# A change to a kernel

A Trainium2 kernel in raw Bass. Each change is traced through the code before it is run; then its result is given, and at the end why.

## The inputs

From the reference program:

~~~python
D_MODEL = 1024
BATCH = 1
SEQ = 256
DEPTH = 2
CHUNK = 64
HEAD_DIM = 64
N_HEADS_ATTN = 8
N_IDX_HEADS = 4
IDX_DIM = 64
TOPK_MAX = 256
Q_BLOCK = 64
N_HEADS_RET = 4
N_HEADS_MLSTM = 4
CONV_WIDTH = 4
ROPE_THETA = 10000.0
N_EXPERTS = 16
N_GROUPS = 4
EXPERTS_PER_GROUP = N_EXPERTS // N_GROUPS
TOP_K_EXPERTS = 2
D_FF_EXPERT = 256
LN_EPS = 1e-5
MIX_ATTN = N_HEADS_ATTN * HEAD_DIM
MIX_RET = N_HEADS_RET * HEAD_DIM
MIX_MLSTM = N_HEADS_MLSTM * HEAD_DIM
D_MIX = MIX_ATTN + MIX_RET + MIX_MLSTM
DEEPNORM_ALPHA = (2.0 * DEPTH) ** 0.25
DEEPNORM_BETA = (8.0 * DEPTH) ** -0.25
SPLIT_SIZES = (
    MIX_ATTN, MIX_ATTN, MIX_ATTN,
    N_IDX_HEADS * IDX_DIM, IDX_DIM, N_IDX_HEADS,
    MIX_RET, MIX_RET, MIX_RET, MIX_RET,
    MIX_MLSTM, MIX_MLSTM, MIX_MLSTM, MIX_MLSTM,
    N_HEADS_MLSTM, N_HEADS_MLSTM,
)
IN_PROJ_WIDTH = sum(SPLIT_SIZES)
SPLIT_OFFSETS = tuple(int(v) for v in np.cumsum((0,) + SPLIT_SIZES)[:-1])
SPLIT_POINTS = SPLIT_OFFSETS[1:]
BLOCK = 128
def setup_inputs(seed=0):
    out = dict(first_inputs(seed))
    for name, value in second_inputs(seed + 1).items():
        if name != "x":
            out[name + "_2"] = value
    return out
def setup_inputs(seed=0):
    import zlib
    import numpy as np
    out = dict(_drawn_inputs(seed))
    spreads = {}
    factors = {'i_bias': 64.0,
     'conv_b': 4.193,
     'lam_k1_2': 5.04,
     'lam_q2_2': 3.417,
     'lam_k2_2': 3.135,
     'gmlp_ln_b_2': 5.255,
     'swa_sinks_2': 4.212,
     'g_ple_gate_2': 4.403}
    for name, (base, spread) in spreads.items():
        noise = np.random.default_rng([zlib.crc32(name.encode()), seed]).standard_normal(out[name].shape)
        drawn = base * np.exp(spread * noise) if base else spread * noise
        out[name] = __import__('jax').numpy.asarray(drawn.astype(out[name].dtype))
    for name, factor in factors.items():
        out[name] = (out[name] * factor).astype(out[name].dtype)
    return out
~~~

## The kernel

This version passes the check below. Parts that the changes do not touch are left out, as marked.

~~~python
from contextlib import ExitStack
import concourse.bass as bass
# ... lines 3 to 8 stand in the diff
AX = mybir.AxisListType
P = 128
D = 1024
SEQ = 256
TT = SEQ // P
KT = D // P
DEPTH = 2
HD = 64
HALF = HD // 2
N = 512
# ... lines 19 to 33 left out
NR = 4
NE = 16
NG = 4
EG = NE // NG
FE = 256
ADA = 6 * D // N
CONV = 4
# ... lines 41 to 46 left out
DFF = 2816
NF = DFF // FE
PLE = 256
# ... lines 50 to 52 left out
GS = 4
GW_MAX = 520
ARENA = 15400
SMALL = 640
DS = 2
ORDER = (
# ... lines 59 to 62 left out
ORDER_D = ([f"dn{e}" for e in range(NE)], [f"dn{e}" for e in range(NF)] + ["up"])
DMAS = ({f"ada{c}": 1 for c in range(ADA)} | {f"gu{e}": 2 for e in range(NE)},
# ... lines 65 to 107 left out
class Done:
    def __init__(self, sem, known):
        self.sem, self.known = sem, known
        self.block, self.l, self.n = None, None, 0
        self.marks, self.per, self.stride, self.first = {}, [0, 0], {}, 0
# ... lines 113 to 116 left out
        self.block, self.l, self.n = block, l, 0
    def end(self):
        self.per[self.block] = self.n
    def loop(self, name, n):
        self.inner, self.inner_n, self.inner_from = name, n, self.n
    def loop_end(self):
        step = self.n - self.inner_from
# ... lines 124 to 126 left out
    def step(self, name=None):
        self.n += 1
        if name is not None:
            self.also(name)
        return 1
    def also(self, name):
        assert (self.block, name) not in self.marks, name
        self.marks[self.block, name] = (self.n, self.inner)
# ... lines 135 to 137 left out
    def before(self, by):
# ... lines 139 to 145 left out
    def at(self, by, name, i=None):
        if not self.known:
            return 1
        n, inner = self.known["marks"][by.block, name]
        if by.block is None:
            return n
        v = by.l * self.known["per"][by.block] + (self.base(by.block) + n)
        return v if inner is None else v + i * self.known["stride"][inner]
    def counted(self):
        return {"marks": self.marks, "per": self.per, "stride": self.stride, "first": self.first}
class Ring:
    def __init__(self, sems, slots, orders, dmas):
        self.sems, self.slot, self.count, self.per = sems, {}, {}, []
        for b, order in enumerate(orders):
            total = [0] * slots
            for c, name in enumerate(order):
                s = c % slots
                total[s] += 16 * dmas[b].get(name, 1)
                self.slot[b, name], self.count[b, name] = s, total[s]
            self.per.append(total)
    def sem(self, by, name):
        return self.sems[self.slot[by.block, name]]
    def level(self, by, name, more=0):
        b, s = by.block, self.slot[by.block, name]
        first = DEPTH * self.per[0][s] if b else 0
        return by.l * self.per[b][s] + (first + self.count[b, name]) + more
def program(nc, ins, out, known):
    ctx = ExitStack()
# ... lines 174 to 187 stand in the diff
        rows = sb("rows", [P, 2, D])
        gb = sb("gb", [P, D])
        ones = sb("ones", [P, N])
        zeros = sb("zeros", [P, P])
        cosf = sb("cosf", [P, TT, HD])
        sinf = sb("sinf", [P, TT, HD])
# ... lines 194 to 213 stand in the diff
                a = a.rearrange("p (a b) -> p a b", a=shape[0])
            elif len(shape) == 3:
                a = a.rearrange("p (a b c) -> p a b c", a=shape[0], b=shape[1])
            return a
        s_used = [0]
        def sc(n):
            a = small[:, s_used[0]:s_used[0] + n]
            s_used[0] += n
            assert s_used[0] <= SMALL
            return a
        psum = ctx.enter_context(nc.psum_tensor("psum", [P, 8, N], F32))
        tensor_done, vector_done, scalar_done = sem("tensor_done"), sem("vector_done"), sem("scalar_done")
        g_landed = [sem(f"g_landed{i}") for i in range(GS)]
        d_landed = [sem(f"d_landed{i}") for i in range(DS)]
        start_loaded, params_loaded, rows_loaded = sem("start_loaded"), sem("params_loaded"), sem("rows_loaded")
        const_loaded, stored, waited = sem("const_loaded"), sem("stored"), sem("waited")
        known = known or {}
        T = Done(tensor_done, known.get("T"))
        V = Done(vector_done, known.get("V"))
        A = Done(scalar_done, known.get("A"))
        S = Done(None, known.get("S"))
        G = Ring(g_landed, GS, ORDER, DMAS)
        DN = Ring(d_landed, DS, ORDER_D, ({}, {}))
        def gslot(block, name):
# ... lines 238 to 243 stand in the diff
        def rows_count(by):
            b = by.block
            return by.l * (16 * ROWS[b]) + (16 * ROWS[b] + (DEPTH * 16 * ROWS[0] if b else 0))
        bank_of, on_bank = {}, {}
        turn = [0]
        def take(name, reader, bank=None, pair=False):
            if bank is None:
                bank = turn[0] + (turn[0] % 2 if pair else 0)
                bank %= 6
                turn[0] = (bank + (2 if pair else 1)) % 6
            banks = (bank, bank + 1) if pair else (bank,)
            for last in dict.fromkeys(on_bank[b] for b in banks if b in on_bank):
                pe.wait_ge(last[0].sem, last[0].at(T, *last[1:]))
                if pair:
                    pe.sem_inc(waited)
            for b in banks:
                on_bank[b] = (reader, ("read", name))
            bank_of[T.block, name] = (bank, pair)
            return psum[:, bank:bank + 2, :] if pair else psum[:, bank, :]
        def bank(E, name):
            b, pair = bank_of[E.block, name]
            return psum[:, b:b + 2, :] if pair else psum[:, b, :]
# ... lines 266 to 276 stand in the diff
        wT = roped.rearrange("p a n -> p (a n)")[:, 768:1536].rearrange("p (a n) -> p a n", a=2)
        hn = rel.rearrange("p a n -> p (a n)")[:, 0:N].rearrange("p (h d) -> p h d", h=8)
        sq = rel.rearrange("p a n -> p (a n)")[:, N:2 * N].rearrange("p (h d) -> p h d", h=8)
        acc = tmp
        grow = ex.rearrange("p a n -> p (a n)").rearrange("p (r n) -> p r n", r=6)
        restart()
        qT2, kT2, at2 = buf(3, SEQ), buf(3, SEQ), buf(2, SEQ)
# ... lines 284 to 297 stand in the diff
        st, agg, rstd = sc(12), sc(2 * TT), sc(2 * TT)
        hs, hv = sc(8), sc(8)
        gcol, den = sc(16), sc(NR)
        ibias, fbias = sc(1), sc(1)
        scores, biased, bmask, onehot, sel, gate = (sc(TT * NE) for _ in range(6))
# ... lines 303 to 310 left out
        block = ctx.enter_context(nc.Block())
# ... lines 312 to 320 left out
        def transposed_x(tag, src, reader):
            for g in range(KT // 2):
                ps = take((tag, g), reader)
# ... lines 324 to 328 left out
        def token_product(ps, t, w, n):
            for k in range(KT):
# ... lines 331 to 363 stand in the diff
                    pe.wait_ge(on_bank[b][0].sem, on_bank[b][0].at(T, *on_bank[b][1:]))
                    pe.sem_inc(waited)
                    del on_bank[b]
# ... lines 367 to 378 stand in the diff
                    e = 1 + j
                    before = (("hid", "loop", j - 1, 1), i) if j else (("hid", "loop", 3, 1), i - 1)
# ... lines 381 to 402 stand in the diff
                ps = take((tag, "S", s), V, pair=True)
                scores_of(ps, s).then_inc(tensor_done, T.step((tag, "S", s)))
            for s in range(min(2, n)):
                score_step(s)
            for s in range(n):
                pe.wait_ge(probs_src(s)[0].sem, probs_src(s)[0].at(T, *probs_src(s)[1:]))
                ps = take((tag, "PT", s), A)
# ... lines 410 to 421 left out
        def pe_first(l):
# ... lines 423 to 425 left out
            pe.wait_ge(vector_done, V.before(T))
            pe.wait_ge(scalar_done, A.before(T))
# ... lines 428 to 460 left out
                last.then_inc(tensor_done, T.step((name, "T", t)))
# ... lines 462 to 553 left out
            def ml_scores(h):
# ... lines 555 to 557 left out
                nc.tensor.matmul(ps[:, 0:SEQ], crows[0:NR, 4 + h, :], grow[0:NR, 3, :], start=True, stop=True).then_inc(tensor_done, T.step(("ml", "M", h)))
                ps = take(("ml", "S", h), V)
                transposed_scores(ps, qkT, h).then_inc(tensor_done, T.step(("ml", "S", h)))
# ... lines 561 to 563 left out
            for h in range(NR):
# ... lines 565 to 570 left out
                nc.tensor.matmul(o1[:, c:c + HD + 1], sT[:, h % 2, SEQ:384], mv[:, 1, h, :], start=False, stop=True).then_inc(tensor_done, T.step(("ml", "PV", h)))
# ... lines 572 to 575 left out
            pe.wait_ge(vector_done, V.at(T, "o_cat"))
            transposed_x("oT", o_cat, A)
            pe.wait_ge(scalar_done, A.at(T, ("oTc", KT // 2 - 1)))
            for h in range(2):
                pe.wait_ge(G.sem(T, f"wo{h}"), G.level(T, f"wo{h}"))
                for t in range(TT):
                    ps = take(("wo", t, h), V)
                    token_product(ps, t, gslot(0, f"wo{h}"), N).then_inc(tensor_done, T.step(("wo", t, h)))
            ada_columns("modf", range(6, 10), 7)
            ada_rows(2, 10)
# ... lines 586 to 599 stand in the diff
        def pe_second(l):
            T.begin(1, l)
            on_bank.clear()
            turn[0] = 0
            pe.wait_ge(vector_done, V.before(T))
            pe.wait_ge(scalar_done, A.before(T))
            pe.wait_ge(params_loaded, params_count(T))
            ps = take("gains", V)
# ... lines 608 to 620 left out
            pe.wait_ge(vector_done, V.at(T, ("hT", KT // 2 - 1)))
            def features(name, blocks):
                pe.wait_ge(G.sem(T, name), G.level(T, name))
# ... lines 624 to 682 left out
            pe_attention("win", WIN, win_scores, lambda s: (sm2[:, s % 2, :], 2 * TT), win_values,
                         lambda s: (A, ("win", "exp", s)), pT2,
                         {0: (("win", "O", 0), V, 6), WG: (("win", "O", 1), V, 7)})
            pe.wait_ge(vector_done, V.at(T, "o_cat"))
            transposed_x("oT", o_cat, A)
            pe.wait_ge(scalar_done, A.at(T, ("oTc", KT // 2 - 1)))
            for h in range(2):
                pe.wait_ge(G.sem(T, f"wo{h}"), G.level(T, f"wo{h}"))
                for t in range(TT):
                    ps = take(("wo", t, h), A)
# ... lines 693 to 703 stand in the diff
                for h in range(2):
                    ps = take(("e", t, h), A)
                    for k in range(PLE // P):
                        last = nc.tensor.matmul(ps, pTT[:, k, t * P:(t + 1) * P], dslot(1, "up")[:, k, h * N:(h + 1) * N],
                                                start=k == 0, stop=k == PLE // P - 1)
                    last.then_inc(tensor_done, T.step(("e", t, h)))
            pe.wait_ge(vector_done, V.at(T, ("xn", "ple")))
            transposed_x("xT3", o_cat, V)
            pe.wait_ge(vector_done, V.at(T, ("hT3", KT // 2 - 1)))
            for h in range(2):
                pe.wait_ge(G.sem(T, f"pg{h}"), G.level(T, f"pg{h}"))
                for t in range(TT):
                    ps = take(("pg", t, h), A)
                    token_product(ps, t, gslot(1, f"pg{h}"), N).then_inc(tensor_done, T.step(("pg", t, h)))
            T.end()
        @block.tensor
        def _(pe):
            pe.wait_ge(start_loaded, 16 * 8)
            nc.tensor.transpose(psum[:, 0, 0:KT], c8, ident[0:KT, 0:KT]).then_inc(tensor_done, T.step("c"))
# ... lines 723 to 730 left out
        def tt(o, a, b, op):
            return nc.vector.tensor_tensor(o, a, b, op)
# ... lines 733 to 782 left out
        def layer_norm(name):
# ... lines 784 to 795 left out
            for t in range(TT):
                ts(x[:, t, :], x[:, t, :], agg[:, 2 * t:2 * t + 1], rstd[:, TT + t:TT + t + 1], ALU.subtract, ALU.mult).then_inc(vector_done, V.step())
# ... lines 798 to 802 left out
        def modulated(tag, name, shift, scale):
            for g in range(KT // 2):
                dve.wait_ge(tensor_done, T.at(V, (tag, g)))
                ps = bank(V, (tag, g))
                for f in range(2):
                    k = 2 * g + f
# ... lines 809 to 835 stand in the diff
            dve.wait_ge(tensor_done, T.before(V))
            for c in range(4):
# ... lines 838 to 852 left out
                    dve.wait_ge(tensor_done, T.at(V, (slots[i - 3][0], "T", slots[i - 3][1])))
# ... lines 854 to 862 left out
            def top_k(t):
# ... lines 864 to 866 left out
                for h in range(NI):
                    prev = cblock[:, C1["vis"] + t * SEQ:C1["vis"] + t * SEQ + nk] if h == 0 else w
# ... lines 869 to 959 left out
            nc.vector.tensor_copy(gcol, ps[:, 0:16]).then_inc(vector_done, V.step(("read", "gcol")))
# ... lines 961 to 998 left out
            tt(hflat, hflat, mo, ALU.mult).then_inc(vector_done, V.step())
            dve.wait_ge(vector_done, V.now())
            head_norm("ml", 8, True)
            nc.vector.tensor_copy(o_cat[:, :, 768:1024], sq.rearrange("p (t h) d -> p t (h d)", t=TT)).then_inc(vector_done, V.step("o_cat"))
# ... lines 1003 to 1025 left out
            nc.vector.tensor_copy(mod[2], ps[:, 0:KT]).then_inc(vector_done, V.step())
            dve.wait_ge(vector_done, V.now())
            ts(mod[3], ps[:, KT:2 * KT], 1.0, None, ALU.add).then_inc(vector_done, V.step(("read", "modf")))
# ... lines 1029 to 1035 stand in the diff
            dve.wait_ge(vector_done, V.now())
            b4, pr = v3(biased, EG), v3(pairs, 6)
            tt(pr[:, :, 0:2], b4[:, :, 0:2], b4[:, :, 2:4], ALU.add).then_inc(vector_done, V.step())
# ... lines 1039 to 1082 left out
                dve.wait_ge(tensor_done, T.at(V, ("dn0", NE - 1) if t == 0 else ("dn1", NE - 1)))
# ... lines 1084 to 1116 left out
        def dve_second(l):
# ... lines 1118 to 1136 left out
            nc.vector.tensor_copy(gcols, ps[:, 0:3 * KT + GG]).then_inc(vector_done, V.step(("read", "gains")))
# ... lines 1138 to 1217 left out
            for s, (t, g) in enumerate(WIN):
# ... lines 1219 to 1223 left out
                for h in range(2):
                    stt(sm2[:, s % 2, h * SEQ:(h + 1) * SEQ], wd, -SWA_SLOPES[h * WG + g] / wscale, ps[:, h, 0:SEQ], ALU.mult, ALU.add).then_inc(vector_done, V.step(("read", ("win", "S", s)) if h else None))
                    dve.wait_ge(vector_done, V.now())
                vmax(nm2, sm2[:, s % 2, :].rearrange("p (h k) -> p h k", h=2)).then_inc(vector_done, V.step())
# ... lines 1228 to 1232 left out
                tt(dsum[:, c:c + WG + 1:WG], sk, msink, ALU.subtract).then_inc(vector_done, V.step())
# ... lines 1234 to 1236 left out
            def win_out(t):
# ... lines 1238 to 1242 left out
                dve.wait_ge(tensor_done, T.at(V, ("win", "PV", (t + 1) * WG - 1)))
                tt(o_cat[:, t, 640:1024].rearrange("p (h d) -> p h d", h=WH), bank(V, ("win", "O", t))[:, 0:WH * HD].rearrange("p (h d) -> p h d", h=WH), over(rinv[:, WH:2 * WH], WH, HD), ALU.mult).then_inc(vector_done, V.step(("read", ("win", "O", t))))
                dve.wait_ge(vector_done, V.now())
# ... lines 1246 to 1254 stand in the diff
            pre_norm("ple")
            gained("xT3", "hT3", 2 * KT)
            for h in range(2):
                for t in range(TT):
                    dve.wait_ge(scalar_done, A.at(V, ("sig", t, h)))
                    o = y2[:, t, h * N:(h + 1) * N]
# ... lines 1261 to 1267 left out
        def _(dve):
# ... lines 1269 to 1272 left out
            nc.vector.memset(cin, 0.0).then_inc(vector_done, V.step())
            dve.wait_ge(vector_done, V.now())
            nc.vector.memset(mv, 1.0).then_inc(vector_done, V.step())
# ... lines 1276 to 1305 left out
            tt(cact[:, :], cact[:, :], psum[:, 0, 0:KT], ALU.mult).then_inc(vector_done, V.step())
# ... lines 1307 to 1316 left out
                dve_second(l)
        def activate(o, a, f, **k):
# ... lines 1319 to 1343 stand in the diff
            act.wait_ge(scalar_done, A.now())
        def act_first(l):
            A.begin(0, l)
            act.wait_ge(vector_done, V.before(A))
            act.wait_ge(tensor_done, T.before(A))
            def rows_T(name, dst, blocks):
                for t in range(TT):
                    act.wait_ge(tensor_done, T.at(A, (name, "T", t)))
                    ps = bank(A, (name, "T", t))
                    copy(dst[:, 0:blocks, t * P:(t + 1) * P], ps[:, 0:blocks * P].rearrange("p (b n) -> p b n", b=blocks)).then_inc(scalar_done, A.step((name, "Tc", t)))
# ... lines 1354 to 1356 left out
            def relu(t):
# ... lines 1358 to 1362 left out
                for h in range(2):
                    activate(rel[:, 2 * h:2 * h + 2, 0:nk], ps[:, h, :].rearrange("p (i k) -> p i k", i=2)[:, :, 0:nk], ACT.Relu).then_inc(scalar_done, A.step(("rel", t) if h else None))
# ... lines 1365 to 1369 left out
            for t in range(TT):
                act.wait_ge(tensor_done, T.at(A, ("av", t)))
                ps = bank(A, ("av", t))
                copy(av[:, t, :], ps).then_inc(scalar_done, A.step(("av", t)))
# ... lines 1374 to 1408 left out
            activate(grow[0:NR, 5, :], grow[0:NR, 4, :], ACT.Exp, scale=-1.0).then_inc(scalar_done, A.step("erow"))
            act.wait_ge(scalar_done, A.now())
            for s, (t, i) in enumerate(ATT):
                nk = (t + 1) * P
                act.wait_ge(vector_done, V.at(A, ("att", "max", s)))
                for h in range(2):
                    o = sm[:, s % 2, h * nk:(h + 1) * nk]
                    c = t * NA + 2 * i + h
                    activate(o, o, ACT.Exp, bias=ngm[:, 2 * (s % 2) + h:2 * (s % 2) + h + 1], accum_out=rsum[:, c:c + 1]).then_inc(scalar_done, A.step(("att", "exp", s) if h else None))
# ... lines 1418 to 1423 left out
                copy(pT[:, s % 2, 0:n], ps[:, 0:n]).then_inc(scalar_done, A.step(("att", "pT", s)))
# ... lines 1425 to 1427 left out
            for h in range(NR):
                act.wait_ge(vector_done, V.at(A, ("ml", "arg", h)))
                activate(wT[:, h % 2, :], wT[:, h % 2, :], ACT.Exp).then_inc(scalar_done, A.step(("ml", "exp", h)))
                act.wait_ge(scalar_done, A.now())
            root_of("ml", hv)
            for g in range(KT // 2):
                act.wait_ge(tensor_done, T.at(A, ("oT", g)))
                ps = bank(A, ("oT", g))
                copy(hT[:, 2 * g:2 * g + 2, :].rearrange("p f n -> p (f n)"), ps).then_inc(scalar_done, A.step(("oTc", g)))
# ... lines 1437 to 1447 stand in the diff
            A.end()
        def sum_squares(name, src):
            for t in range(TT):
                activate(junk, src[:, t, :], ACT.Square, accum_out=agg[:, t:t + 1]).then_inc(scalar_done, A.step((name, "ss") if t else None))
                act.wait_ge(scalar_done, A.now())
            root_of(name, rstd[:, 0:TT])
        def act_second(l):
            A.begin(1, l)
            act.wait_ge(vector_done, V.before(A))
            act.wait_ge(tensor_done, T.before(A))
            act.wait_ge(vector_done, V.at(A, "lsum"))
            activate(lsum, lsum, ACT.Exp).then_inc(scalar_done, A.step("lexp"))
# ... lines 1460 to 1463 left out
            copy(wsT.rearrange("p g n -> p (g n)"), ps).then_inc(scalar_done, A.step("wsT"))
# ... lines 1465 to 1468 left out
            copy(pTT.rearrange("p k n -> p (k n)"), ps).then_inc(scalar_done, A.step("pT"))
            act.wait_ge(scalar_done, A.now())
            A.also(("read", "p"))
            def features(name, dst, blocks):
                for b in range(0, blocks, 2):
# ... lines 1474 to 1476 left out
                    copy(dst[:, b:b + n, :].rearrange("p f n -> p (f n)"), ps[:, 0:n * SEQ]).then_inc(scalar_done, A.step((name, "c", b // 2)))
# ... lines 1478 to 1500 left out
            def diff_exp(s):
                act.wait_ge(vector_done, V.at(A, ("diff", "max", s)))
                for c in range(2):
                    o = sm2[:, s % 2, c * SEQ:(c + 1) * SEQ]
                    k = 2 * (s % 2) + c
                    activate(o, o, ACT.Exp, bias=ngm[:, k:k + 1], scale=DQK ** -0.5, accum_out=rsum[:, k:k + 1]).then_inc(scalar_done, A.step(("diff", "exp", s) if c else None))
# ... lines 1507 to 1512 left out
            for t in range(TT):
                act.wait_ge(vector_done, V.at(A, ("diff", "var", t)))
                activate(hv[:, 0:DH], hv[:, 0:DH], ACT.Sqrt).then_inc(scalar_done, A.step(("diff", "sqrt", t)))
                act.wait_ge(scalar_done, A.now())
            for s, (t, g) in enumerate(WIN):
                act.wait_ge(vector_done, V.at(A, ("win", "max", s)))
                for h in range(2):
                    o = sm2[:, s % 2, h * SEQ:(h + 1) * SEQ]
                    k, c = 2 * (s % 2) + h, t * NA + h * WG + g
                    activate(o, o, ACT.Exp, bias=ngm[:, k:k + 1], scale=HD ** -0.5, accum_out=rsum[:, c:c + 1]).then_inc(scalar_done, A.step(("win", "exp", s) if h else None))
                    act.wait_ge(scalar_done, A.now())
                if g == WG - 1:
                    d = dsum[:, t * WH:(t + 1) * WH]
                    activate(d, d, ACT.Exp).then_inc(scalar_done, A.step(("win", "sink", t)))
                    act.wait_ge(scalar_done, A.now())
                probs_T("win", s, 2 * SEQ)
            for g in range(KT // 2):
                act.wait_ge(tensor_done, T.at(A, ("oT", g)))
                ps = bank(A, ("oT", g))
# ... lines 1532 to 1537 stand in the diff
                    ps = bank(A, ("wo", t, h))
                    copy(y2[:, t, h * N:(h + 1) * N], ps).then_inc(scalar_done, A.step(("read", ("wo", t, h))))
                    act.wait_ge(scalar_done, A.now())
# ... lines 1541 to 1546 stand in the diff
                act.wait_ge(tensor_done, T.at(A, ("dn0", NF - 1) if t == 0 else ("dn1", NF - 1)))
                for h in range(2):
                    copy(y2[:, t, h * N:(h + 1) * N], psum[:, 4 + 2 * t + h, :]).then_inc(scalar_done, A.step(("read", ("acc", 2 * t + h))))
                    act.wait_ge(scalar_done, A.now())
            sum_squares(("post", "ffn"), y2)
            for t in range(TT):
                for h in range(2):
                    act.wait_ge(tensor_done, T.at(A, ("e", t, h)))
                    ps = bank(A, ("e", t, h))
                    copy((e2 if t == 0 else e2b)[:, h * N:(h + 1) * N], ps).then_inc(scalar_done, A.step(("read", ("e", t, h))))
# ... lines 1557 to 1559 left out
            for h in range(2):
                for t in range(TT):
                    act.wait_ge(tensor_done, T.at(A, ("pg", t, h)))
                    ps = bank(A, ("pg", t, h))
                    activate(y2[:, t, h * N:(h + 1) * N], ps, ACT.Sigmoid).then_inc(scalar_done, A.step(("sig", t, h)))
# ... lines 1565 to 1570 left out
        def _(a):
            act.wait_ge(tensor_done, T.at(A, "c"))
            activate(cact[:, :], psum[:, 0, 0:KT], ACT.Sigmoid).then_inc(scalar_done, A.step("sigc"))
# ... lines 1574 to 1586 left out
        def experts_load(ne, gu_src, dn_src, freed_g, freed_d):
            n = NIT[ne]
            b = S.block
            def one(e, number, wait_g, wait_d):
                if wait_g is not None:
                    sp.wait_ge(wait_g[0].sem, wait_g[0].at(S, *wait_g[1:]))
                gate_w, up_w = gu_src(number)
                g = gslot(b, f"gu{e}")
                s = g_landed[G.slot[b, f"gu{e}"]]
                load(g[:, :, 0:FE], gate_w, s)
                load(g[:, :, FE:2 * FE], up_w, s)
                if wait_d is not None:
                    sp.wait_ge(wait_d[0].sem, wait_d[0].at(S, *wait_d[1:]))
                load(dslot(b, f"dn{e}"), dn_src(number), d_landed[DN.slot[b, f"dn{e}"]])
# ... lines 1601 to 1734 left out
            sp.wait_ge(tensor_done, T.at(S, ("dn1", NF - 2)))
# ... lines 1736 to 1744 left out
        def _(sp):
# ... lines 1746 to 1769 left out
def kernel(**inputs):
# ... lines 1771 to 1780 left out
    _, known = build(None)
    nc, _ = build(known)
    r = _run(nc, [arrays], core_ids=[0])
    return r.results[0]["out_x"].reshape(1, SEQ, D)
~~~

## The check

Each version is built for the chip and then run in the instruction-level simulator with its race detector on. The run must end, and the outputs must be finite and agree with the reference within bounds. A version can fail by a data race, a semaphore race, a deadlock, NaN or inf, wrong values, a read of memory that it has not written, or a refusal by the build. The simulator fills memory that was never written with NaN and refuses most reads of bytes that still belong to an earlier tile.

## Change 1, to the kernel above

~~~diff
--- before.py
+++ after.py
@@ -3,6 +3,7 @@
 from concourse import mybir
 import numpy as np
 F32 = mybir.dt.float32
+F32R = mybir.dt.float32r
 I32 = mybir.dt.int32
 ALU = mybir.AluOpType
 ACT = mybir.ActivationFunctionType
@@ -174,14 +175,18 @@
     with ctx:
         def sb(name, shape, dt=F32):
             return ctx.enter_context(nc.sbuf_tensor(name, shape, dt))
+        def sb_parts(name, shape):
+            with nc.sbuf_tensor(name, shape, F32) as whole:
+                pass
+            return whole, ctx.enter_context(nc.sbuf_tensor(f"{name}_parts", shape, F32R))
         def sem(name):
             return ctx.enter_context(nc.semaphore(name))
         pe, dve, act, sp = nc.tensor, nc.vector, nc.scalar, nc.sync
-        gring = sb("gring", [P, GS, KT, GW_MAX])
-        dring = sb("dring", [P, DS, FE // P, D])
+        gring, gring_rest = sb_parts("gring", [P, GS, KT, GW_MAX])
+        dring, dring_rest = sb_parts("dring", [P, DS, FE // P, D])
         x = sb("x", [P, TT, D])
-        hT = sb("hT", [P, KT, SEQ])
-        o_cat = sb("o_cat", [P, TT, D])
+        hT, hT_parts = sb_parts("hT", [P, KT, SEQ])
+        o_cat, o_cat_parts = sb_parts("o_cat", [P, TT, D])
         cshared = sb("cshared", [P, C_SHARED])
         cblock = sb("cblock", [P, C1_W])
         crows = sb("crows", [ADA, 8, P])
@@ -194,20 +199,20 @@
         cact = sb("cact", [P, KT])
         wr = sb("wr", [P, KT, NE])
         br = sb("br", [P, NE])
-        ex = sb("ex", [P, 3, TT * FE])
+        ex, ex_parts = sb_parts("ex", [P, 3, TT * FE])
         sact = ex[:, 0, :].rearrange("p (t f) -> p t f", t=TT)
         hid = ex[:, 1, :].rearrange("p (t f) -> p t f", t=TT)
-        hidT = ex[:, 2, :].rearrange("p (t f n) -> p t f n", t=TT, f=FE // P)
+        hidT = ex_parts[:, 2, :].rearrange("p (t f n) -> p t f n", t=TT, f=FE // P)
         small = sb("small", [P, SMALL])
         tmp = sb("tmp", [P, 2, N])
-        arena = sb("arena", [P, ARENA])
+        arena, arena_parts = sb_parts("arena", [P, ARENA])
         ident = cshared[:, 0:P]
         used = [0]
         def restart():
             used[0] = 0
-        def buf(*shape):
+        def buf(*shape, of=arena):
             size = int(np.prod(shape))
-            a = arena[:, used[0]:used[0] + size]
+            a = of[:, used[0]:used[0] + size]
             used[0] += size
             assert used[0] <= ARENA, used[0]
             if len(shape) == 2:
@@ -238,6 +243,10 @@
             return gring[:, G.slot[block, name]]
         def dslot(block, name):
             return dring[:, DN.slot[block, name]]
+        def g_rest(block, name):
+            return gring_rest[:, G.slot[block, name]]
+        def d_rest(block, name):
+            return dring_rest[:, DN.slot[block, name]]
         def params_count(by):
             b = by.block
             return by.l * (16 * PARAMS[b]) + (16 * PARAMS[b] + (DEPTH * 16 * PARAMS[0] if b else 0))
@@ -266,11 +275,12 @@
         roped = buf(3, N)
         idxT, aqT, akT, rrT = buf(3, SEQ), buf(4, SEQ), buf(4, SEQ), buf(4, SEQ)
         av, rv, rg = buf(TT, N), buf(TT, 256), buf(TT, 256)
-        cin, qkT = buf(4, SEQ + CONV - 1), buf(4, SEQ)
-        mv, mo = buf(TT, NR, HD + 1), buf(TT, 256)
+        qkT, mo = buf(4, SEQ), buf(TT, 256)
         rel, bias = buf(NI, SEQ), buf(TT, SEQ)
         score = buf(SEQ)
         sm, pT = buf(2, N), buf(2, N)
+        tail = used[0]
+        cin, mv = buf(4, SEQ + CONV - 1), buf(TT, NR, HD + 1)
         brow = buf(N)
         convw = buf(4, CONV + 1)
         sT = roped.rearrange("p a n -> p (a n)")[:, 0:768].rearrange("p (a n) -> p a n", a=2)
@@ -284,14 +294,25 @@
         cT2 = buf(4, SEQ)
         avcv, buv, vn, wsT = buf(TT, N), buf(TT, N), buf(TT, GW), buf(GG, P)
         wsp = buf(GG, P)
-        sm2, pT2 = buf(2, N), buf(2, N)
+        pT2 = buf(2, N)
         hn2, sq2 = buf(DH, HD), buf(DH, HD)
-        prow, pTT = buf(TT, PLE), buf(PLE // P, SEQ)
+        sm2 = buf(2, N)
+        prow = buf(TT, PLE)
         grows, glnrow, subrow = buf(P), buf(2, GW), buf(HD)
         lamrow = buf(4, DQK)
         e2, e2b = gb[:, :], buf(D)
-        y2 = arena[:, 0:TT * D].rearrange("p (t n) -> p t n", t=TT)
         junk = sm2.rearrange("p a n -> p (a n)")
+        restart()
+        w_hi = [buf(KT, N, of=arena_parts) for _ in range(2)]
+        d_hi = [buf(FE // P, D, of=arena_parts) for _ in range(2)]
+        hidT_lo = buf(TT, FE // P, P, of=arena_parts)
+        assert used[0] <= tail, (used[0], tail)
+        used[0] = tail
+        y2, pTT = buf(TT, D), buf(PLE // P, SEQ)
+        used[0] = tail
+        h_hi = (o_cat_parts[:, :, :].rearrange("p t n -> p (t n)").rearrange("p (k n) -> p k n", k=KT),
+                buf(KT, SEQ, of=arena_parts))
+        h_lo = hT_parts
         mod = [sc(KT) for _ in range(4)]
         iw, ngm, rsum = sc(TT * NI), sc(2 * 2), sc(TT * NA)
         rinv, top8 = sc(TT * NA), sc(8)
@@ -331,33 +352,38 @@
                 last = nc.tensor.matmul(ps[:, 0:n], hT[:, k, t * P:(t + 1) * P], w[:, k, 0:n],
                                         start=k == 0, stop=k == KT - 1)
             return last
+        def split_product(ps, hi, lo, w, w_rest, start, stop):
+            nc.tensor.matmul(ps, hi, w, start=start, stop=False)
+            nc.tensor.matmul(ps, hi, w_rest, start=False, stop=False)
+            return nc.tensor.matmul(ps, lo, w, start=False, stop=stop)
         def feature_product(ps, w, c0, m, at):
             for k in range(KT):
                 last = nc.tensor.matmul(ps[0:m, at:at + SEQ], w[:, k, c0:c0 + m], hT[:, k, :],
                                         start=k == 0, stop=k == KT - 1)
             return last
-        def pe_experts(ne, start, block_no):
+        def pe_experts(ne, start, block_no, routed=None):
             n = NIT[ne]
-            def gu(e, t, i, name, read):
-                if t == 0:
-                    pe.wait_ge(G.sem(T, f"gu{e}"), G.level(T, f"gu{e}", 0 if i is None else i * 32))
-                if read is not None:
-                    pe.wait_ge(vector_done, V.at(T, *read))
-                token_product(psum[:, t, :], t, gslot(block_no, f"gu{e}"), N).then_inc(tensor_done, T.step(name))
+            def gu(e, t, i, name, before):
+                if before is not None:
+                    pe.wait_ge(vector_done, V.at(T, *before))
+                w, w_rest = w_hi[e % 2], g_rest(block_no, f"gu{e}")
+                for k in range(KT):
+                    last = split_product(psum[:, t, :], h_hi[block_no][:, k, t * P:(t + 1) * P], h_lo[:, k, t * P:(t + 1) * P],
+                                         w[:, k, :], w_rest[:, k, 0:N], k == 0, k == KT - 1)
+                last.then_inc(tensor_done, T.step(name))
             def tr(t, i, name, hid_name):
                 pe.wait_ge(vector_done, V.at(T, hid_name, i))
                 for f in range(FE // P):
                     last = nc.tensor.transpose(psum[:, 2 + t, f * P:(f + 1) * P], hid[:, t, f * P:(f + 1) * P], ident)
                 last.then_inc(tensor_done, T.step(name))
-            def dn(e, t, i, name, copied, more, first=False, final=False):
-                pe.wait_ge(scalar_done, A.at(T, *copied))
-                if t == 0:
-                    pe.wait_ge(DN.sem(T, f"dn{e}"), DN.level(T, f"dn{e}", more))
-                w = dslot(block_no, f"dn{e}")
+            def dn(e, t, i, name, copied, first=False, final=False):
+                pe.wait_ge(vector_done, V.at(T, *copied))
+                w, w_rest = d_hi[e % 2], d_rest(block_no, f"dn{e}")
                 for f in range(FE // P):
                     for h in range(2):
-                        last = nc.tensor.matmul(psum[:, 4 + 2 * t + h, :], hidT[:, t, f, :], w[:, f, h * N:(h + 1) * N],
-                                                start=first and f == 0, stop=final and f == FE // P - 1)
+                        last = split_product(psum[:, 4 + 2 * t + h, :], hidT[:, t, f, :], hidT_lo[:, t, f, :],
+                                             w[:, f, h * N:(h + 1) * N], w_rest[:, f, h * N:(h + 1) * N],
+                                             first and f == 0, final and f == FE // P - 1)
                 last.then_inc(tensor_done, T.step(name))
             for b in range(8):
                 if b in on_bank:
@@ -367,12 +393,14 @@
             pe.wait_ge(start[0].sem, start[0].at(T, *start[1:]))
             for h in range(2):
                 nc.tensor.matmul(psum[:, 6 + h, :], zeros[0:1, :], ones[0:1, :], start=True, stop=False)
-            gu(0, 0, None, ("gu0", 0), None)
+            gu(0, 0, None, ("gu0", 0), (("parts", 0), None))
+            if routed is not None:
+                routed()
             gu(0, 1, None, ("gu1", 0), None)
             tr(0, None, ("tr", 0, 0), ("hid", 0, 0))
-            gu(1, 0, None, ("gu0", 1), (("hid", 0, 0), None))
+            gu(1, 0, None, ("gu0", 1), (("parts", 1), None))
             tr(1, None, ("tr", 0, 1), ("hid", 0, 1))
-            dn(0, 0, None, ("dn0", 0), (("hidT", 0, 0), None), 0, first=True)
+            dn(0, 0, None, ("dn0", 0), (("hidT", 0, 0), None), first=True)
             with nc.tensor.Fori(0, n) as i:
                 T.loop(f"pe{block_no}", n)
                 for j in range(4):
@@ -381,22 +409,22 @@
                     gu(e, 1, i, ("gu1", "loop", j), before)
                     tr(0, i, ("tr", "loop", j, 0), ("hid", "loop", j, 0))
                     copied = (("hidT", "loop", j - 1, 1), i) if j else (("hidT", "loop", 3, 1), i - 1)
-                    dn(e - 1, 1, i, ("dn1", "loop", j), copied, i * 32)
-                    gu(e + 1, 0, i, ("gu0", "loop", j), (("hid", "loop", j, 0), i))
+                    dn(e - 1, 1, i, ("dn1", "loop", j), copied)
+                    gu(e + 1, 0, i, ("gu0", "loop", j), (("parts", "loop", j), i))
                     tr(1, i, ("tr", "loop", j, 1), ("hid", "loop", j, 1))
-                    dn(e, 0, i, ("dn0", "loop", j), (("hidT", "loop", j, 0), i), i * 32)
+                    dn(e, 0, i, ("dn0", "loop", j), (("hidT", "loop", j, 0), i))
                 T.loop_end()
             for e in range(1 + 4 * n, ne):
                 prev = ("loop", 3) if e == 1 + 4 * n else (e - 1,)
                 it = n - 1 if e == 1 + 4 * n else None
                 gu(e, 1, None, ("gu1", e), (("hid", *prev, 1), it))
                 tr(0, None, ("tr", e, 0), ("hid", e, 0))
-                dn(e - 1, 1, None, ("dn1", e - 1), (("hidT", *prev, 1), it), 0)
+                dn(e - 1, 1, None, ("dn1", e - 1), (("hidT", *prev, 1), it))
                 if e + 1 < ne:
-                    gu(e + 1, 0, None, ("gu0", e + 1), (("hid", e, 0), None))
+                    gu(e + 1, 0, None, ("gu0", e + 1), (("parts", e + 1), None))
                 tr(1, None, ("tr", e, 1), ("hid", e, 1))
-                dn(e, 0, None, ("dn0", e), (("hidT", e, 0), None), 0, final=e == ne - 1)
-            dn(ne - 1, 1, None, ("dn1", ne - 1), (("hidT", ne - 1, 1), None), 0, final=True)
+                dn(e, 0, None, ("dn0", e), (("hidT", e, 0), None), final=e == ne - 1)
+            dn(ne - 1, 1, None, ("dn1", ne - 1), (("hidT", ne - 1, 1), None), final=True)
         def pe_attention(tag, steps, scores_of, widths, values_of, probs_src, probs_T, outs):
             n = len(steps)
             def score_step(s):
@@ -586,14 +614,16 @@
             ada_rows(3, 11)
             pe.wait_ge(vector_done, V.at(T, "ln1"))
             transposed_x("xT2", x, V)
-            pe.wait_ge(vector_done, V.at(T, ("hT2", KT // 2 - 1)))
-            ps = take("router", A)
-            for t in range(TT):
-                for k in range(KT):
-                    last = nc.tensor.matmul(ps[:, t * NE:(t + 1) * NE], hT[:, k, t * P:(t + 1) * P], wr[:, k, :],
-                                            start=k == 0, stop=k == KT - 1)
-            last.then_inc(tensor_done, T.step("router"))
-            pe_experts(NE, (V, ("hT2", KT // 2 - 1)), 0)
+            def router():
+                ps = psum[:, 3, :]
+                h_hi0 = o_cat[:, :, :].rearrange("p t n -> p (t n)").rearrange("p (k n) -> p k n", k=KT)
+                for t in range(TT):
+                    for k in range(KT):
+                        for n, part in enumerate((h_hi0, hT)):
+                            last = nc.tensor.matmul(ps[:, t * NE:(t + 1) * NE], part[:, k, t * P:(t + 1) * P], wr[:, k, :],
+                                                    start=k == 0 and n == 0, stop=k == KT - 1 and n == 1)
+                last.then_inc(tensor_done, T.step("router"))
+            pe_experts(NE, (V, ("hT2", "parts")), 0, router)
             T.end()
         DIFF = [(t, h) for t in range(TT) for h in range(DH)]
         WIN = [(t, g) for t in range(TT) for g in range(WG)]
@@ -693,11 +723,11 @@
                     token_product(ps, t, gslot(1, f"wo{h}"), N).then_inc(tensor_done, T.step(("wo", t, h)))
             pe.wait_ge(vector_done, V.at(T, ("xn", "ffn")))
             transposed_x("xT2", o_cat, V)
-            pe_experts(NF, (V, ("hT2", KT // 2 - 1)), 1)
+            pe_experts(NF, (V, ("hT2", "parts")), 1)
             for b in range(4):
                 on_bank[4 + b] = (A, ("read", ("acc", b)))
             for t in range(TT):
-                on_bank[t], on_bank[2 + t] = (V, ("hid", NF - 1, t)), (A, ("hidT", NF - 1, t))
+                on_bank[t], on_bank[2 + t] = (V, ("hid", NF - 1, t)), (V, ("hidT", NF - 1, t))
             pe.wait_ge(DN.sem(T, "up"), DN.level(T, "up"))
             pe.wait_ge(scalar_done, A.at(T, "pT"))
             for t in range(TT):
@@ -809,27 +839,47 @@
                     ts(hT[:, k, :], ps[:, f * SEQ:(f + 1) * SEQ], scale[:, k:k + 1], shift[:, k:k + 1], ALU.mult, ALU.add).then_inc(vector_done, V.step(("read", (tag, g)) if f else None))
                     dve.wait_ge(vector_done, V.now())
                 V.also((name, g))
+        def input_rest(name):
+            for g in range(KT // 2):
+                dve.wait_ge(scalar_done, A.at(V, (name, "hi", g)))
+                tt(h_lo[:, 2 * g:2 * g + 2, :], hT[:, 2 * g:2 * g + 2, :], h_hi[V.block][:, 2 * g:2 * g + 2, :], ALU.subtract).then_inc(vector_done, V.step((name, "parts") if g == KT // 2 - 1 else None))
+        def weights_rest(e, i, rounded, name):
+            w, w_rest, hi = gslot(V.block, f"gu{e}"), g_rest(V.block, f"gu{e}"), w_hi[e % 2]
+            for q in range(2):
+                k = slice(q * KT // 2, (q + 1) * KT // 2)
+                dve.wait_ge(scalar_done, A.at(V, (*rounded, q), i))
+                tt(w_rest[:, k, 0:N], w[:, k, 0:N], hi[:, k, :], ALU.subtract).then_inc(vector_done, V.step(name if q else None))
         def dve_experts(ne, gated):
             n = NIT[ne]
-            def one(e, silu, i, name, column):
+            def one(e, i, step, name, column, following):
                 for t in range(TT):
-                    dve.wait_ge(scalar_done, A.at(V, (*silu, t), i))
+                    dve.wait_ge(scalar_done, A.at(V, ("silu", *step, t), i))
                     up = psum[:, t, FE:2 * FE]
                     if gated:
                         stt(hid[:, t, :], up, column(t), sact[:, t, :], ALU.mult, ALU.mult).then_inc(vector_done, V.step((*name, t)))
                     else:
                         tt(hid[:, t, :], up, sact[:, t, :], ALU.mult).then_inc(vector_done, V.step((*name, t)))
+                    if t == 0:
+                        if following is not None:
+                            weights_rest(e + 1, i, ("w_hi", *following), ("parts", *following))
+                        dve.wait_ge(scalar_done, A.at(V, ("d_hi", *step), i))
+                        d = dslot(V.block, f"dn{e}")
+                        tt(d_rest(V.block, f"dn{e}"), d, d_hi[e % 2], ALU.subtract).then_inc(vector_done, V.step())
+                for t in range(TT):
+                    dve.wait_ge(scalar_done, A.at(V, ("hidT", *step, t), i))
+                    tt(hidT_lo[:, t, :, :].rearrange("p f n -> p (f n)"), psum[:, 2 + t, 0:FE],
+                       hidT[:, t, :, :].rearrange("p f n -> p (f n)"), ALU.subtract).then_inc(vector_done, V.step(("hidT", *step, t)))
             def static_column(e):
                 return lambda t: gate[:, t * NE + e:t * NE + e + 1]
-            one(0, ("silu", 0), None, ("hid", 0), static_column(0))
+            one(0, None, (0,), ("hid", 0), static_column(0), (1,))
             with nc.vector.Fori(0, n) as i:
                 V.loop(f"dve{V.block}", n)
                 for j in range(4):
-                    one(None, ("silu", "loop", j), i, ("hid", "loop", j),
-                        lambda t, j=j: gate[:, bass.ds(i * 4 + (t * NE + 1 + j), 1)])
+                    one(1 + j, i, ("loop", j), ("hid", "loop", j),
+                        lambda t, j=j: gate[:, bass.ds(i * 4 + (t * NE + 1 + j), 1)], ("loop", j))
                 V.loop_end()
             for e in range(1 + 4 * n, ne):
-                one(e, ("silu", e), None, ("hid", e), static_column(e))
+                one(e, None, (e,), ("hid", e), static_column(e), (e + 1,) if e + 1 < ne else None)
         def dve_first(l):
             V.begin(0, l)
             dve.wait_ge(scalar_done, A.before(V))
@@ -1029,7 +1079,9 @@
             dve.wait_ge(vector_done, V.now())
             gate_row(10, 0)
             gate_row(11, 1)
+            weights_rest(0, None, ("w_hi", 0), ("parts", 0))
             modulated("xT2", "hT2", mod[2], mod[3])
+            input_rest("hT2")
             dve.wait_ge(scalar_done, A.at(V, "router"))
             v3 = lambda a, n: a.rearrange("p (t n) -> p t n", n=n)
             tt(v3(biased, NE), v3(scores, NE), br[:, :].unsqueeze(1).to_broadcast([P, TT, NE]), ALU.add).then_inc(vector_done, V.step())
@@ -1246,9 +1298,11 @@
             win_out(0)
             win_out(1)
             V.also("o_cat")
+            weights_rest(0, None, ("w_hi", 0), ("parts", 0))
             post_norm("mix", 0)
             pre_norm("ffn")
             gained("xT2", "hT2", KT)
+            input_rest("hT2")
             dve_experts(NF, False)
             dve.wait_ge(vector_done, V.now())
             post_norm("ffn", 1)
@@ -1319,25 +1373,40 @@
             return nc.scalar.activation(o, a, f, **k)
         def copy(o, a):
             return nc.scalar.activation(o, a, ACT.Copy)
+        def rounded_weights(e, i, more, name):
+            act.wait_ge(G.sem(A, f"gu{e}"), G.level(A, f"gu{e}", more))
+            w = gslot(A.block, f"gu{e}")
+            for q in range(2):
+                k = slice(q * KT // 2, (q + 1) * KT // 2)
+                copy(w_hi[e % 2][:, k, :], w[:, k, 0:N]).then_inc(scalar_done, A.step(("w_hi", *name, q)))
+        def rounded_input(name):
+            for g in range(KT // 2):
+                act.wait_ge(vector_done, V.at(A, (name, g)))
+                copy(h_hi[A.block][:, 2 * g:2 * g + 2, :], hT[:, 2 * g:2 * g + 2, :]).then_inc(scalar_done, A.step((name, "hi", g)))
         def act_experts(ne):
             n = NIT[ne]
-            def one(gu0, gu1, trs, i0, i, silu, copied):
-                for t, (gu, it) in enumerate(((gu0, i0), (gu1, i))):
-                    act.wait_ge(tensor_done, T.at(A, gu, it))
-                    activate(sact[:, t, :], psum[:, t, 0:FE], ACT.Silu).then_inc(scalar_done, A.step((*silu, t)))
+            def one(e, i, i0, more, gu0, gu1, step, following):
+                act.wait_ge(tensor_done, T.at(A, gu0, i0))
+                activate(sact[:, 0, :], psum[:, 0, 0:FE], ACT.Silu).then_inc(scalar_done, A.step(("silu", *step, 0)))
+                if following is not None:
+                    rounded_weights(e + 1, i, more, following)
+                act.wait_ge(DN.sem(A, f"dn{e}"), DN.level(A, f"dn{e}", more))
+                copy(d_hi[e % 2], dslot(A.block, f"dn{e}")).then_inc(scalar_done, A.step(("d_hi", *step)))
+                act.wait_ge(tensor_done, T.at(A, gu1, i))
+                activate(sact[:, 1, :], psum[:, 1, 0:FE], ACT.Silu).then_inc(scalar_done, A.step(("silu", *step, 1)))
                 for t in range(TT):
-                    act.wait_ge(tensor_done, T.at(A, (*trs, t), i))
-                    copy(hidT[:, t, :, :].rearrange("p f n -> p (f n)"), psum[:, 2 + t, 0:FE]).then_inc(scalar_done, A.step((*copied, t)))
-            one(("gu0", 0), ("gu1", 0), ("tr", 0), None, None, ("silu", 0), ("hidT", 0))
+                    act.wait_ge(tensor_done, T.at(A, ("tr", *step, t), i))
+                    copy(hidT[:, t, :, :].rearrange("p f n -> p (f n)"), psum[:, 2 + t, 0:FE]).then_inc(scalar_done, A.step(("hidT", *step, t)))
+            one(0, None, None, 0, ("gu0", 0), ("gu1", 0), (0,), (1,))
             with nc.scalar.Fori(0, n) as i:
                 A.loop(f"act{A.block}", n)
                 for j in range(4):
-                    first = (("gu0", "loop", j - 1), i) if j else (("gu0", "loop", 3), i - 1)
-                    one(first[0], ("gu1", "loop", j), ("tr", "loop", j), first[1], i, ("silu", "loop", j), ("hidT", "loop", j))
+                    gu0, i0 = (("gu0", "loop", j - 1), i) if j else (("gu0", "loop", 3), i - 1)
+                    one(1 + j, i, i0, i * 32, gu0, ("gu1", "loop", j), ("loop", j), ("loop", j))
                 A.loop_end()
             for e in range(1 + 4 * n, ne):
-                first = (("gu0", "loop", 3), n - 1) if e == 1 + 4 * n else (("gu0", e), None)
-                one(first[0], ("gu1", e), ("tr", e), first[1], None, ("silu", e), ("hidT", e))
+                gu0, i0 = (("gu0", "loop", 3), n - 1) if e == 1 + 4 * n else (("gu0", e), None)
+                one(e, None, i0, 0, gu0, ("gu1", e), (e,), (e + 1,) if e + 1 < ne else None)
         def root_of(name, var, o=None):
             act.wait_ge(vector_done, V.at(A, (name, "var")))
             activate(var, var, ACT.Sqrt).then_inc(scalar_done, A.step((name, "sqrt")))
@@ -1437,11 +1506,12 @@
                 act.wait_ge(scalar_done, A.now())
                 A.also(("read", ("oT", g)))
             root_of("ln1", rstd[:, 0:TT])
+            rounded_weights(0, None, 0, (0,))
+            rounded_input("hT2")
             act.wait_ge(tensor_done, T.at(A, "router"))
-            ps = bank(A, "router")
+            ps = psum[:, 3, :]
             activate(scores, ps[:, 0:TT * NE], ACT.Sigmoid).then_inc(scalar_done, A.step("router"))
             act.wait_ge(scalar_done, A.now())
-            A.also(("read", "router"))
             act_experts(NE)
             act.wait_ge(scalar_done, A.now())
             root_of("ln2", rstd[:, 0:TT])
@@ -1532,6 +1602,7 @@
                 copy(hT[:, 2 * g:2 * g + 2, :].rearrange("p f n -> p (f n)"), ps).then_inc(scalar_done, A.step(("oTc", g)))
                 act.wait_ge(scalar_done, A.now())
                 A.also(("read", ("oT", g)))
+            rounded_weights(0, None, 0, (0,))
             for h in range(2):
                 for t in range(TT):
                     act.wait_ge(tensor_done, T.at(A, ("wo", t, h)))
@@ -1541,6 +1612,7 @@
             sum_squares(("post", "mix"), y2)
             act.wait_ge(vector_done, V.at(A, ("x", "mix")))
             sum_squares(("pre", "ffn"), x)
+            rounded_input("hT2")
             act_experts(NF)
             act.wait_ge(scalar_done, A.now())
             for t in range(TT):
~~~

### Trace

1. The diff, hunk by hunk.
- `F32R` is added.
- `sb_parts` allocates an F32 tensor, frees it, then allocates an F32R tensor of the same shape. It is used for `gring`, `dring`, `hT`, `o_cat`, `ex` and `arena`.
- `hidT` moves to `ex_parts`; `buf` gains `of=`; `g_rest` and `d_rest` are added.
- Arena, block 0: `cin` and `mv` move behind `tail`, ahead of `brow` and `convw`.
- Arena, block 1: `sm2` is reordered. `w_hi`, `d_hi`, `hidT_lo` start at 0. `y2`, `pTT` and `h_hi[1]` start at `tail`.
- `split_product` issues three F32R matmuls.
- `gu` and `dn` lose their ring waits and wait on `vector_done`.
- The router moves into `pe_experts`, with bank 3 now fixed.
- `on_bank[2+t]` now names V.
- VectorE gains `input_rest`, `weights_rest`, `d_rest`, `hidT_lo`.
- ScalarE gains `rounded_weights`, `rounded_input`, `d_hi`.
- The loader is unchanged.

2. Arena sums, in words, with `NI` = 4.
- Before `tail`: `roped` 1536, `idxT` 768, three of 1024 = 3072, `av/rv/rg` 2048, `qkT` 1024, `mo` 512, `rel` 1024, `bias` 512, `score` 256, `sm/pT` 2048. `tail` = 12800.
- Expert buffers: `w_hi` 0..8191, `d_hi` 8192..12287, `hidT_lo` 12288..12799. The total 12800 meets the assert.
- Behind `tail`: 1036 + 520 + 512 + 20 = 2088, ending at 14888, under 15400.
- `y2` covers 12800..14847, `pTT` 14848..15359, `h_hi[1]` 12800..14847.
- SBUF use does not grow if each F32R tensor takes the freed address; the design needs that aliasing.

3. Do the new block 1 places overlap live buffers? `GW`, `GG`, `DH`, `DQK` are left out. The mix is 1024 wide with the window part at 640:1024, so 256 and 384 remain for the other two parts. With `GW` 256, `GG` 4, `DH` 6:
- 2048 + 1024 + 2048 + 512 + 512 + 512 = 6656; `pT2` ends at 7680, `hn2/sq2` at 8448, `sm2` at 9472.
- `prow` ends at 9984, `grows` 10112, `glnrow` 10624, `subrow` 10688, `lamrow` about 10816, `e2b` about 11840.
- `junk` lies outside `w_hi[0]` (0..4095), which is the only expert buffer live during `sum_squares`. `pTT` lies above everything else.
- `e2b` overlaps `d_hi[1]` and is written after the experts.
These sums rest on inferred constants, and they show no clash.

4. Operand legality. The Trainium skill, "PSUM — Partial Sum Buffer", mentions float32r matmuls running on trn2. Both operands in `split_product` are F32R views. The router uses the F32 views `o_cat`, `hT` with F32 `wr`. `hidT_lo` takes one PSUM input only. No DMA gets an F32R destination, so no cast arises. Nothing printed forces a refusal.

5. Early `rounded_weights(0)`. In block 0 it follows `root_of("ln1")`, which waits on VectorE after the `wo` results, so attention has left 0..4095. In block 1 it follows the `oTc` copies, which wait on `("oT", g)`, behind `o_cat`. `weights_rest(0)` waits `("w_hi", 0, q)`, and `("parts", 0)` is the wait of the first `gu`. That chain is closed.

6. `h_hi` and `h_lo`. `rounded_input` waits V `("hT2", g)`.
- Block 0 writes `o_cat`, whose `oT` readers finished long before.
- Block 1 writes over `y2`, after `("x", "mix")` and `("hT2", g)`.
- `y2` is rewritten after `("dn0", NF-1)`. `gu1` of the last expert precedes it on TensorE, where matmuls complete in order (the Trainium skill, "TensorE: Matmul & The Clock Gate").
- `input_rest` waits A `(name, "hi", g)`, and PE starts on `("hT2", "parts")`.
No gap shows here.

7. Router in bank 3. The `on_bank` loop clears all banks before it. `tr(1)` of expert 0 overwrites bank 3 after V `("hid", 0, 1)`, which follows V's wait on A `"router"`. That wait closes it.

8. `gu` waits. `gu(e+1, 0)` formerly waited `("hid", e, 0)` and now waits `("parts", e+1)`, the next-but-one V increment, which is later in VectorE's in-order queue. Counts only rise, so bank 0 is free. In the loop, A steps `("w_hi", "loop", j, q)` differ from `("w_hi", 1, q)`. The tail names `(e+1,)` start above `1 + 4n`, so marks do not collide.

9. Reuse of `w_hi` and `d_hi`.
- `w_hi[(e+1)%2]` is written after A waits `gu0(e)`, which follows `gu1(e-1)`.
- `d_hi[e%2]` was read by `dn1(e-2)`, which precedes `gu0(e)` in PE order: for j = 1, e = 2, `dn(0,1)` then `gu(2,0)` in j = 0.
- V's reads of `d_hi` for e-2 precede `("parts", e)`, which `gu0(e)` waits for.
All three hold.

10. `hidT` and `hidT_lo`.
- A writes `hidT[0]` of e after `tr(e,0)`, behind `dn0(e-1)`. It writes `hidT[1]` after `tr(e,1)`, behind `dn1(e-1)`.
- V's read of `hidT` for e-1 precedes `hid(e)`, which gates `tr`.
- V reads bank 2+t only after A's copy. The next `tr` waits a later `hid`.
- V's new order: hid(e,0), parts, d_rest, hid(e,1), hidT(e,0), hidT(e,1). PE needs hid(e,0), hidT(e-1,1), parts(e+1), hid(e,1), hidT(e,0), which matches without a cycle.

11. Ring waits against the loader. A now waits for `dn{e}` before `silu(e,1)`, earlier than PE did.
- With `DS` = 2, `dn{e}` reuses the slot of `dn{e-2}`, free after `dn1(e-2)`. That step precedes `gu0(e)` and needs nothing of expert e's A work.
- A waits `gu{e+1}` after `silu(e,0)`. In the loader `gu{e+1}` follows `dn{e}`, and needs `gu1(e-3)`. Both are reachable.
- Levels use `more = i*32`, as before: slot stride 32 for `gu` over four experts, 2×16 for `dn`.
- Slot release still follows PE marks. The PE reads of `w_rest` come after the A and V accesses.
- The `freed_g` and `freed_d` names are left out.

12. `sact[:, 0]` for e is written after `gu0(e)`, behind `("parts", e)` and so `hid(e-1,0)`. `sact[:, 1]` follows `gu1(e)`, which waits `hid(e-1,1)`. For e = 0 there is no earlier reader inside the experts.

13. Values. hi·w + hi·rest + lo·w drops only lo·rest, a second-order term. The router adds (hi + lo)·wr in fp32. `start` is set once per bank for `gu`; in the router, the t = 0 group ends before t = 1 starts.

14. Weighing. No certain fault appears on the printed lines. The riskiest new access is V's in-place write of `d_rest` over the ring slot that A just read. `A.at(V, ("d_hi", *step), i)` closes it, and `dn` waits the later `("hidT", …)`. Remaining risk lies in the builder's handling of F32R and aliasing, and in the block 1 layout inferred in step 3. The version is expected to pass.

Verdict before the run: it passes the check (chance of passing: 66 in 100).

### Result

The version read memory that it had not written, or went out of bounds.

~~~text
RuntimeError: Attempt to read data for sbuf tensor o_cat (id: 13) accessed memory that's potentially conflicting with
  - o_cat_parts (line 181, 
~~~

## Trying a fix

The message, cut after `o_cat_parts (line 181,`, refuses a read through `o_cat` (id 13) of bytes last written through `o_cat_parts`. In block 0 `rounded_input` writes `h_hi[0]`, a view of `o_cat_parts`. `router()` starts after `("hT2", "parts")` and reads the same bytes through `h_hi0 = o_cat[...]`; the change set this off. Its other operand `hT` has the same slip, since `input_rest` wrote those bytes through `hT_parts`. `gu` reads both through their F32R names. One repair is to give the fp32 router operands whose bytes belong to the F32 names. Before `input_rest`, `hT` still holds the unsplit fp32 sum. The router can read it there, in bank 3, if VectorE waits for `"router"` before overwriting `hT`. Reading the parts with F32R weights would instead round `wr`.

~~~diff
--- before.py
+++ after.py
@@ -391,10 +391,10 @@
                     pe.sem_inc(waited)
                     del on_bank[b]
+            if routed is not None:
+                routed()
             pe.wait_ge(start[0].sem, start[0].at(T, *start[1:]))
             for h in range(2):
                 nc.tensor.matmul(psum[:, 6 + h, :], zeros[0:1, :], ones[0:1, :], start=True, stop=False)
             gu(0, 0, None, ("gu0", 0), (("parts", 0), None))
-            if routed is not None:
-                routed()
             gu(0, 1, None, ("gu1", 0), None)
             tr(0, None, ("tr", 0, 0), ("hid", 0, 0))
@@ -616,11 +616,10 @@
             transposed_x("xT2", x, V)
             def router():
+                pe.wait_ge(vector_done, V.at(T, ("hT2", KT // 2 - 1)))
                 ps = psum[:, 3, :]
-                h_hi0 = o_cat[:, :, :].rearrange("p t n -> p (t n)").rearrange("p (k n) -> p k n", k=KT)
                 for t in range(TT):
                     for k in range(KT):
-                        for n, part in enumerate((h_hi0, hT)):
-                            last = nc.tensor.matmul(ps[:, t * NE:(t + 1) * NE], part[:, k, t * P:(t + 1) * P], wr[:, k, :],
-                                                    start=k == 0 and n == 0, stop=k == KT - 1 and n == 1)
+                        last = nc.tensor.matmul(ps[:, t * NE:(t + 1) * NE], hT[:, k, t * P:(t + 1) * P], wr[:, k, :],
+                                                start=k == 0, stop=k == KT - 1)
                 last.then_inc(tensor_done, T.step("router"))
             pe_experts(NE, (V, ("hT2", "parts")), 0, router)
@@ -1082,4 +1081,5 @@
             weights_rest(0, None, ("w_hi", 0), ("parts", 0))
             modulated("xT2", "hT2", mod[2], mod[3])
+            dve.wait_ge(tensor_done, T.at(V, "router"))
             input_rest("hT2")
             dve.wait_ge(scalar_done, A.at(V, "router"))
~~~

The router now reads only `hT`, whose bytes VectorE wrote through the F32 name, and `input_rest` overwrites them after `"router"`. TensorE needs only `("hT2", KT // 2 - 1)` for it, so no cycle forms, and the bank loop has cleared bank 3. The first fault may have hidden others: the loader's release points for arena buffers such as `prow`, now under `d_hi`, are left out and may allow a race. Repeated layers and F32R values are also untested, so passing is only somewhat likelier than not. Chance of passing: 57 in 100.

The patched version passed the check.

The pass confirms that the router's reads were the fault and shows no second one, the guessed race over `prow` included; the patched version was not run on a chip. The patch cures the fault but gives up the router's place after the first `gu`: VectorE's `input_rest` now waits for the whole router. The move and the wait were not tested apart.

## Why change 1 failed

The rule comes from the check and the message, not from a skill page: the simulator refuses most reads under one tensor's name of bytes that another tensor owns, even where semaphores order the write before the read. In the earlier kernel the router read `hT`, which had one name and was written under it by `modulated`.

By the code only the checker objects to the failing version: the bytes hold the intended values, and the wait on `("hT2", "parts")` orders both writes before the router. On a chip: not run.

The trace in hindsight. Step 6 went wrong: "Block 0 writes `o_cat`, whose `oT` readers finished long before." The write goes through `o_cat_parts`, as `h_hi = (o_cat_parts[:, :, :]...` shows.

Step 4 noted "The router uses the F32 views `o_cat`, `hT`" but tested only dtype legality. Step 7 checked only bank 3. No step asked which name last wrote the bytes the router reads. Setting `h_hi0 = o_cat[...]` beside `h_hi[0]`, and `hT` beside `h_lo = hT_parts`, shows both mismatches in printed lines. Step 14's "No certain fault appears on the printed lines" was therefore false, and it left aliasing as a vague builder risk.

Step 2's sums recount correctly: 12800, 14888, 15359. Step 3's totals rest on guessed `GW`, `GG`, `DH`; the printed code fixes only the window part, `WH * HD` = 384 columns, and not how the other 640 divide, so the 256 and 384 there are inferred, as the step says. Step 11's "needs `gu1(e-3)`" is a guess, since `freed_g` is not printed.

To carry over. When a change lays two SBUF tensors over the same bytes, such as an F32 and an F32R name, check for each read that the last write to those bytes used the same tensor. For most reads, correct semaphore order does not satisfy the simulator if the names differ.
